# A change to a kernel

A Trainium2 kernel in raw Bass. Each change is traced through the code before it is run; then its result is given, and at the end why.

## The inputs

From the reference program:

~~~python
D_MODEL = 1024
BATCH = 1
SEQ = 512
DEPTH = 2
N_MIXERS = 3
ROPE_THETA = 500000.0
NORM_EPS = 1e-6
BLOCK = 128
NEG_INF = -1e30
SWA_HEADS = 16
SWA_KV_HEADS = 4
SWA_HEAD_DIM = D_MODEL // SWA_HEADS
SWA_GROUP = SWA_HEADS // SWA_KV_HEADS
SWA_WINDOW = 128
SWA_ROT = SWA_HEAD_DIM // 4
RWKV_HEAD_DIM = 64
RWKV_HEADS = D_MODEL // RWKV_HEAD_DIM
RWKV_DECAY_LORA = 64
RWKV_A_LORA = 64
RWKV_GATE_LORA = 160
RWKV_GN_EPS = 64e-5
MLA_HEADS = 16
MLA_NOPE = 64
MLA_ROPE = 32
MLA_V = 64
MLA_Q_LORA = 384
MLA_KV_LORA = 256
FFN_DIM = 2816
CONV_WIDTH = 3
F32 = jnp.float32
DEPTH_2 = 1
N_MEM = 256
A_HEADS = 4
A_HEAD_DIM = 64
A_V_DIM = 2 * A_HEAD_DIM
B_GROUPS = ((128, 1), (512, 4), (2048, 16))
B_HEADS_PER_GROUP = 4
B_HEAD_DIM = 128
C_HEADS = 4
C_HEAD_DIM = 128
N_BRANCHES = 3
BRANCH_WIDTH = 512
D_FF = -(-8 * D_MODEL // (3 * 256)) * 256
Q_BLOCK = 128
EPS = 1e-6
ALIBI_MAX_BIAS = 8.0
A_QK_COLS = A_HEADS * 2 * A_HEAD_DIM
A_V_COLS = A_HEADS * A_V_DIM
D_IN = sum(IN_SIZES)
def setup_inputs(seed=0):
    out = dict(first_inputs(seed))
    for name, value in second_inputs(seed + 1).items():
        if name != "x":
            out[name + "_2"] = value
    return out
def setup_inputs(seed=0):
    import zlib
    import numpy as np
    out = dict(_drawn_inputs(seed))
    spreads = {}
    factors = {'swa_q_gain': 6.419,
     'swa_k_gain': 5.587,
     'swa_sinks': 8.0,
     'rwkv_w1': 4.434,
     'rwkv_w2': 4.402,
     'rwkv_lnx_b': 7.229,
     'norm_mix_2': 4.928,
     'b_gate_2': 8.0,
     'a_q_norm_2': 8.0,
     'a_k_norm_2': 8.0,
     'a_lambda_q2_2': 44.368,
     'a_lambda_k2_2': 200.0,
     'a_subln_2': 29.43,
     'b_q_norm_2': 8.0,
     'b_k_norm_2': 8.0,
     'mem_norm_2': 8.0,
     'c_q_norm_2': 8.0,
     'c_k_norm_2': 8.0,
     'norm_ffn_2': 5.373}
    for name, (base, spread) in spreads.items():
        noise = np.random.default_rng([zlib.crc32(name.encode()), seed]).standard_normal(out[name].shape)
        drawn = base * np.exp(spread * noise) if base else spread * noise
        out[name] = __import__('jax').numpy.asarray(drawn.astype(out[name].dtype))
    for name, factor in factors.items():
        out[name] = (out[name] * factor).astype(out[name].dtype)
    return out
~~~

## The kernel

This version passes the check below. Parts that the changes do not touch are left out, as marked.

~~~python
import math
from contextlib import ExitStack
import numpy as np
import concourse.bass as bass
from concourse import mybir
F32 = mybir.dt.float32
F32R = mybir.dt.float32r
ALU = mybir.AluOpType
ACT = mybir.ActivationFunctionType
AX = mybir.AxisListType
P = 128
T = 512
D = 1024
KT = D // P
TT = T // P
FFN = 2816
FT = FFN // P
N_MEM = 256
# ... lines 19 to 23 left out
C = 64
# ... lines 25 to 57 left out
def constants():
# ... lines 59 to 76 left out
    before, upto = [], []
# ... lines 78 to 81 left out
    after = [np.where(half_ == q, i > t, i < t) for q in range(2)]
# ... lines 83 to 93 left out
    col = np.arange(896)[None, :]
# ... lines 95 to 112 left out
    def inc(self, ins, name):
        assert self.names[self.n % len(self.names)] == name, (name, self.names[self.n % len(self.names)])
        ins.then_inc(self.sem, 1)
        self.n += 1
    def wait(self, eng, j, name):
        eng.wait_ge(self.sem, j * len(self.names) + self.index[name] + 1)
# ... lines 119 to 121 left out
def build(nc, ctx, x_in, mem_in, w_in, vec_in, row_in, const_in, small_in, x_spill, out):
# ... lines 123 to 136 left out
    def at(off, *dims):
        n = int(np.prod(dims))
        assert off + n <= TOTAL, off + n
        v = arena[:, off:off + n]
        if len(dims) == 1:
            return v
        if len(dims) == 2:
            return v.rearrange("p (a b) -> p a b", a=dims[0])
        return v.rearrange("p (a b c) -> p a b c", a=dims[0], b=dims[1])
# ... lines 146 to 211 left out
        for _, n in cut(kts):
# ... lines 213 to 229 left out
        before = [u for u in range(max(0, t - 2 * LIN_BANKS), t) if bank_index(u) == bank_index(t)]
# ... lines 231 to 251 left out
    def unit_list():
        out_ = []
        def add(ph, **k):
# ... lines 255 to 269 left out
    NBUF = 8
# ... lines 271 to 343 left out
    def att(ph):
        return M if ph.startswith("swa") else B
    hn = {}
    nh = 0
    for name, n in [("swa_k", 2), ("swa_q", 8), ("a_q", 4), ("a_k", 4), ("a_o", 4)] + \
            [(f"b_{w}{h}", 3) for h in range(4) for w in "qk"] + [("c_k", 4), ("c_q", 4)]:
        hn[name] = nh
# ... lines 351 to 354 left out
    for name, h0 in hn.items():
# ... lines 356 to 374 left out
    for name in ["swa_k", "swa_q"]:
        for i, t in enumerate(tiles_of[name]):
            release[t] = (swa_normed, hn[name] + i + 1)
# ... lines 378 to 434 left out
    for name, n, source, v0 in [("tok0", 8, None, 0), ("swa_o", 8, None, 0), ("ch0", 8, None, 0), ("hid0", FT, hid_ready, 0),
                                ("xv", 48, xv_ready, 0), ("z", 8, z_ready, 0), ("ch1", 8, None, 0),
                                ("hid1", FT, hid_ready, FT), ("mix", 8, N_H, 8), ("a_o", 4, HN_Q, hn["a_o"]),
# ... lines 438 to 441 left out
    def act_split(act, name, i, src, dst):
# ... lines 443 to 445 left out
        act.activation(dst[0], src((s0 + i) % 2), ACT.Copy).then_inc(act_high, 1)
    def dve_split(dve, name, i, src, dst):
        s0 = SG[name][0]
        dve.wait_ge(act_high, s0 + i + 1)
        dve.tensor_tensor(dst[1], src((s0 + i) % 2), dst[0].bitcast(F32), ALU.subtract).then_inc(act_low, 1)
# ... lines 451 to 463 left out
    R = Mem()
    R.k = at(XAT, KT, T)
    PADDED = at(o, KT, T + 2)
    R.h = PADDED[:, :, 1:T + 1]; R.xx = at(o + KT * (T + 2), KT, T)
    o += 2 * KT * T + 2 * KT
    RAT = o
    R.r = at(o, KT, T); o += KT * T
    R.v = at(o, TT, D); o += TT * D
    W1H = o
    R.w1h = at(o, T); o += T
    R.a1h = at(o, T); o += T
    R.g1h = at(o, 2, T); o += 2 * T
    R.xv = [pair(o, KT, T), pair(o + 2 * KT * T, KT, T)]
    o += 4 * KT * T
    R.stmp = at(o, 2, T); o += 2 * T
    R.vt = at(o, T); o += T
    assert o <= TOTAL, o
    o = BASE
    R.w2 = [at(o + 2 * P * i, 2, P) for i in range(2)]
# ... lines 483 to 486 left out
    assert o <= BASE + 2 * KT * T, o
    o = BASE + 4 * KT * T + 2 * KT + 4 * T
    CORE = o
    R.AR, R.BK = [], []
    for i in range(2):
        R.AR.append([at(o + 1024 * d, NC, 2, C) for d in range(2)]); o += 2048
        R.BK.append([[at(o + 1024 * d + 512 * i_, T) for i_ in range(2)] for d in range(2)]); o += 2048
    R.Y = [[at(o + 1024 * i + 512 * d, TT, 2, C) for d in range(2)] for i in range(2)]; o += 2048
# ... lines 495 to 500 stand in the diff
    R.P4 = at(o, 2, 2, P); o += 512
    R.X = at(o, 2, C); o += P
    R.SA = at(o, 2, C); o += P
    R.S = at(o, 2, C); o += P
    R.sum = at(o, 2, C); o += P
    R.bp, R.zt = at(o, T), at(o + T, T); o += 2 * T
    R.F = [at(o + 16 * i, 2 * NC) for i in range(2)]; o += 32
    R.E, R.cc, R.dd = at(o, 2, NC), at(o + 16, 2, NC), at(o + 32, 2, NC); o += 48
    R.bon = [at(o + 8 * i, 8) for i in range(2)]; o += 16
    R.m8, R.v8 = at(o, 8), at(o + 8, 8); o += 16
# ... lines 511 to 513 left out
    R.g2 = [g2_slot] * (KT - 1) + [at(TMP + 512 * 11, 2, P)]
    R.z = [[nc.alloc_sbuf_tensor_at(f"z_{part}{j}", [P, T], F32R, offset=start + 4 * (a + j * T))[:, :]
            for part, a in (("high", CORE), ("low", RAT))] for j in range(KT)]
# ... lines 517 to 521 left out
    VARIANTS = [("rw_v", 3), ("rw_w1", 1), ("rw_k", 2), ("rw_a1", 4), ("rw_r", 0), ("rw_g1", 5)]
    XV = KT * len(VARIANTS)
    N_KP = 1
    PRE_PE = ["ss", "sw0", "sa0", "sw1", "sa1"]
    PRE_ACT = ["ksq", "rn", "sw0", "sa0", "sw1", "sa1", "er0", "ea0", "ei0", "er1", "ea1", "ei1", "F"]
    PRE_DVE = ["mx", "kkn", "G0", "G1", "AR0", "AR1"]
    PRE_POOL = ["kd0", "kd1", "BK0", "BK1", "kds"]
    BON_PE, BON_DVE = ["sum"], ["rkk", "bon"]
# ... lines 530 to 540 stand in the diff
                (("pre_pe", PRE_PE), ("pre_act", PRE_ACT), ("pre_dve", PRE_DVE), ("pre_pool", PRE_POOL),
                 ("bonus_pe", BON_PE), ("bonus_dve", BON_DVE), ("gate_pe", GATE_PE), ("gate_dve", GATE_DVE),
                 ("post_pe", POST_PE), ("post_act", POST_ACT), ("post_dve", POST_DVE),
                 ("inv_pe", INV_PE), ("inv_act", INV_ACT), ("inv_dve", INV_DVE), ("inv_pool", INV_POOL),
                 ("seq_pe", SEQ_PE), ("seq_act", SEQ_ACT), ("seq_dve", SEQ_DVE))]
    late_piece = pieces_of[tiles_of["rw_o"][0]][0] + SPLITS - 1
    slot_high, slot_low = wsplit[late_piece % SPLITS]
    R.h_high = [slot_high[:, 0:T], slot_high[:, T:2 * T]]
    R.h_low = [nc.alloc_sbuf_tensor_at(f"lora_low{i}", [P, T], F32R, offset=start + 4 * (W1H + i * T))[:, :] for i in range(2)]
    R.w2_high = [slot_low[:, 2 * P * i:2 * P * i + 2 * P].rearrange("p (a b) -> p a b", a=2) for i in range(2)]
    R.w2_low = [nc.alloc_sbuf_tensor_at(f"w2_low{i}", [P, 2 * P], F32R, offset=start + 4 * (BASE + 2 * P * i))[:, :]
                .rearrange("p (a b) -> p a b", a=2) for i in range(2)]
    h_high, h_low = sem("lora_hidden_high"), sem("lora_hidden_low")
    w2_high, w2_low = sem("w2_high"), sem("w2_low")
    ITERS = KT * TT
    PI, PJ, PX, PP = psum[0:2], psum[2:4], psum[4:6], psum[6:8]
    both_x, both_p = (banks[:, 1024 * k:1024 * k + 1024].rearrange("p (h b) -> p h b", h=2) for k in (2, 3))
    hf = lambda i: slice(64 * i, 64 * i + 64)
# ... lines 559 to 565 left out
    def pe_rwkv(pe, tile, two_tiles, turn_values, wait_split):
        rp, ra, rd, rg, bp, bd, tp, td, op, oa, od, p2, a2, d2, g2, pc, ac, dc = steps()
# ... lines 568 to 570 left out
        def lora(j, n, bank):
            d = int(n[2])
            src, i = (R.w1h, 0) if n[:2] == "sw" else (R.a1h, 1)
            if j == 0:
                pe.wait_ge(w2_full[0], 16)
                rp.inc(pe.matmul(bank, R.w2[0][hf(d), i, :], src[hf(d), :], start=True, stop=True), n)
# ... lines 577 to 579 left out
            hi, lo = R.w2_high[j % 2][hf(d), i, :], R.w2_low[j % 2][hf(d), i, :]
            pe.matmul(bank, hi, R.h_high[i][hf(d), :], start=True, stop=False)
            pe.matmul(bank, hi, R.h_low[i][hf(d), :], start=False, stop=False)
            rp.inc(pe.matmul(bank, lo, R.h_high[i][hf(d), :], start=False, stop=True), n)
# ... lines 584 to 588 left out
        def gate(j, bank):
            pe.wait_ge(g2_full, 16 * (j + 1))
            pe.matmul(bank, R.g2[j][:, 0, :], R.g1h[:, 0, :], start=True, stop=False)
            tp.inc(pe.matmul(bank, R.g2[j][0:32, 1, :], R.g1h[0:32, 1, :], start=False, stop=True), "gate")
        def turn_y(j, n, bank):
            od.wait(pe, j, "bp" if n == "bt" else "yn")
            for t in range(TT):
                src = R.bp[:, t * P:(t + 1) * P] if n == "bt" else R.Y[j % 2][0][:, t, :, :].rearrange("p a b -> p (a b)")
                mm = pe.transpose(bank[:, t * P:(t + 1) * P], src, ident)
# ... lines 598 to 609 left out
        def aux_gate(i):
            j = i // TT
            if i % TT == 2 and j >= 2:
                bd.wait(pe, j, "bon")
                gate(j - 2, PP[1])
# ... lines 615 to 628 left out
        def scores(i):
# ... lines 630 to 634 left out
            if i:
                a2.wait(pe, i - 1, "Q2_1")
            for q in range(2):
                for p in range(2):
                    d, ch, n = lane(c, q, p)
                    for h in range(2):
                        mm = pe.matmul(PJ[h][hf(p), C * q:C * q + C], AR[d][hf(h), n, 0, :], BK[d][0][hf(h), C * n:C * n + C],
                                       start=True, stop=True)
            p2.inc(mm, "NT")
            if i:
                d2.wait(pe, i - 1, "U6_1")
            for k in range(2):
                for q in range(2):
                    for p in range(2):
                        d, ch, n = lane(c, q, p)
                        for h in range(2):
# ... lines 651 to 684 stand in the diff
                d2.wait(pe, i, f"U3_{h}")
                lhs = lambda r, q: R.D[r, h, q, :]
# ... lines 687 to 700 stand in the diff
            ch = lane(c, 0, h)[1]
            for k in range(2):
                pe.transpose(PJ[h][:, P * k:P * k + P], R.BK[j % 2][h][k][:, ch * P:(ch + 1) * P], ident)
            v = lambda r, q: R.v[r, lane(c, q, r.start // 64)[1], j * P + C * h:j * P + C * h + C]
            p2.inc(product(PJ[h], 2 * P, lambda r, q: R.AM[i % 2][r, h, q, C:2 * C], v), f"T_{h}")
        def read_state(it, q):
            j, c, st = it // TT, it % TT, 2 * it + q
            if st:
                dc.wait(pe, st - 1, "S")
                ac.wait(pe, st - 1, "Y")
            for k in range(2):
                for p in range(2):
                    d, ch, n = lane(c, q, p)
                    for h in range(2):
                        mm = pe.matmul(PX[h][hf(p), C * k:C * k + C], R.AR[j % 2][d][hf(h), n, k, :], R.S[hf(h), d, :],
                                       start=True, stop=k == 0)
            pc.inc(mm, "R")
        def values(it, c, q, p, h):
            return R.v[hf(p), lane(c, q, p)[1], it // TT * P + C * h:it // TT * P + C * h + C]
        def solve(it, q):
            c, st = it % TT, 2 * it + q
            d2.wait(pe, it, "U6_1")
            dc.wait(pe, st, "X")
            for h in range(2):
                for p in range(2):
                    mm = pe.matmul(PP[0][hf(p), C * h:C * h + C], R.U[it % 2][hf(p), h, q, :], R.X[hf(p), h, :],
                                   start=True, stop=True)
            pc.inc(mm, "SA")
            for h in range(2):
                for p in range(2):
                    pe.matmul(PX[h][hf(p), C:2 * C], R.AM[it % 2][hf(p), h, q, 2 * C:3 * C], values(it, c, q, p, h),
                              start=False, stop=False)
        def advance_state(it, q):
            c, st = it % TT, 2 * it + q
            ac.wait(pe, st, "SA")
            last = c == TT - 1 and q == 1
            for k in (() if last else (1, 0)):
                for h in range(2):
                    for d in range(2):
                        g = d ^ q
                        mm = pe.matmul(PP[d][hf(h), P:P + C], R.TK[it % 2][hf(g), d, P * k + C * h:P * k + C * h + C],
                                       values(it, c, q, g, h) if k else R.SA[hf(g), h, :], start=k == 1, stop=k == 0)
            if not last:
                pc.inc(mm, "S")
            for h in range(2):
                for p in range(2):
                    mm = pe.matmul(PX[h][hf(p), C:2 * C], R.AM[it % 2][hf(p), h, q, 0:C], R.SA[hf(p), h, :],
                                   start=False, stop=True)
                if last and h == 0:
                    pc.inc(mm, "S")
            pc.inc(mm, "Y")
        eye = kview(kp_rw, 2, "eye64")
# ... lines 753 to 766 left out
        for i, (name, _) in enumerate(VARIANTS):
# ... lines 768 to 778 left out
        pe.wait_ge(kp_full, 16 * N_KP)
        for i in range(ITERS + 1):
            off, seq = i < ITERS, i > 0
            if off:
                scores(i)
            if seq:
                read_state(i - 1, 0)
            if i == ITERS:
# ... lines 787 to 801 stand in the diff
            if off:
                tokens(i, 0)
                tokens(i, 1)
                grow(i, 0, 4)
                grow(i, 1, 4)
            if seq:
                read_state(i - 1, 1)
            if i == ITERS:
# ... lines 810 to 825 stand in the diff
            if seq:
                advance_state(i - 1, 1)
        turn_y(KT - 1, "bt", psum[7])
        z_split = lambda kt: R.z[kt]
        def z_ready(kt):
            if kt == KT - 2:
                turn_y(KT - 1, "yt", psum[6])
            wait_split(pe, "z", kt)
# ... lines 834 to 836 left out
    def act_rwkv(act, link, copy_tiles):
# ... lines 838 to 857 left out
        rp, ra, rd, rg, bp, bd, tp, td, op, oa, od, p2, a2, d2, g2, pc, ac, dc = steps()
# ... lines 859 to 910 left out
        for i, (name, _) in enumerate(VARIANTS):
# ... lines 912 to 948 left out
        for i in range(ITERS + 1):
            off, seq = i < ITERS, i > 0
            j, c = i // TT, i % TT
            more = j + 1 < KT
            def ev(name, h, dst, n):
                p2.wait(act, i, f"{name}_{h}")
                a2.inc(act.activation(dst, PJ[h][:, 0:n], ACT.Copy), f"{name}_{h}")
# ... lines 956 to 958 left out
            def outputs(q):
                it = i - 1
                pc.wait(act, 2 * it + q, "Y")
                for p in range(2):
                    d, ch, n = lane(it % TT, q, p)
                    o_ = act.activation(R.Y[it // TT % 2][d][hf(p), ch, :, :], both_x[hf(p), :, C:2 * C], ACT.Copy)
                ac.inc(o_, "Y")
            flat = lambda v: v.rearrange("p a b -> p (a b)")
            if off:
# ... lines 968 to 977 left out
                for h in range(2):
                    ev("S1", h, flat(R.P2[:, h, :, :]), 256)
# ... lines 980 to 982 left out
            if seq:
                solved(0)
            if off:
                for h in range(2):
                    ev("S2", h, flat(R.P4[:, h, :, :]), 256)
                if c == 3 and more:
                    factor(j + 1, "er1")
                for h in range(2):
                    ev("S3", h, flat(R.D[:, h, :, :]), P)
# ... lines 992 to 995 left out
            if seq:
                outputs(0)
            if off:
# ... lines 999 to 1014 left out
                for h in range(2):
                    ev("Q1", h, flat(R.P2[:, h, :, :]), 256)
# ... lines 1017 to 1020 left out
            if seq:
                solved(1)
            if off:
                for h in range(2):
                    ev("Q2", h, flat(R.P2[:, h, :, :]), 256)
# ... lines 1026 to 1029 left out
            if seq:
# ... lines 1031 to 1043 left out
    def pool_rwkv(pool, advance, advance_tiles, load_back):
        rp, ra, rd, rg, bp, bd, tp, td, op, oa, od, p2, a2, d2, g2, pc, ac, dc = steps()
        def load_w2(j):
            pool.dma_start(R.w2[j % 2], small_in[:, 0:2 * D].rearrange("p (a b) -> p a b", a=2)[:, :, j * P:(j + 1) * P]) \
                .then_inc(w2_full[j % 2], 16)
        def load_g2(j):
            pool.dma_start(R.g2[j], small_in[:, 2 * D:4 * D].rearrange("p (a b) -> p a b", a=2)[:, :, j * P:(j + 1) * P]) \
                .then_inc(g2_full, 16)
        eye = kview(kp_rw, 2, "eye64")
        pl = linker(pool, sem("pool_core"))
        def k_a(j, d):
# ... lines 1055 to 1058 left out
            pl(pool.tensor_scalar(kdd[d], sa[d], vcol("k_a", j), omka[:, j:j + 1], ALU.mult, ALU.add))
# ... lines 1060 to 1066 left out
        def k_sum(j):
            rg.wait(pool, j, "BK1")
            rg.inc(pool.tensor_tensor(kdd[0], kdd[0], kdd[1], ALU.add), "kds")
        for name, _ in VARIANTS[:4]:
# ... lines 1071 to 1092 left out
            pool.wait_ge(w2_high, j)
            pool.tensor_tensor(flat(R.w2_low[j % 2]), flat(R.w2[j % 2]), flat(R.w2_high[j % 2]).bitcast(F32), ALU.subtract) \
                .then_inc(w2_low, 1)
        for i in range(ITERS):
            j, c = i // TT, i % TT
            more = j + 1 < KT
            if c == 0 and j + 2 < KT:
                rp.wait(pool, j, "sa1")
# ... lines 1101 to 1106 stand in the diff
                k_sum(j)
            if i == 0:
                hidden_low(0)
                second_low(1)
                hidden_low(1)
            if i == TT:
                advance_tiles(tiles_of["rw_g1"][0:1])
            if c == 0 and j == KT - 1:
                rd.wait(pool, j, "AR1")
                load_back()
            if c == 0 and j >= 3:
                tp.wait(pool, j - 3, "gate")
                load_g2(j - 2)
            if c == 3 and j == KT - 1:
                tp.wait(pool, j - 2, "gate")
# ... lines 1122 to 1137 left out
    def dve_rwkv(dve, link, move_values):
        h, s = R.h, R.xx
        link(dve.memset(PADDED[:, :, 0:T + 2:T + 1], 0.0))
        link(dve.tensor_scalar(omv, vec[:, VEC["mu"] + 24:VEC["mu"] + 32], -1.0, 1.0, ALU.mult, ALU.add))
        link(dve.tensor_scalar(hmv, vec[:, VEC["mu"] + 24:VEC["mu"] + 32], 0.5, None, ALU.mult))
        dve.wait_ge(N_RS, NORMS.index("tok1") + 1)
        def normed(kt):
# ... lines 1145 to 1147 left out
            link(dve.tensor_tensor(s[:, kt, :], PADDED[:, kt, 0:T], PADDED[:, kt, 2:T + 2], ALU.add))
        def low(n_):
            dve_split(dve, "xv", n_, lambda p: R.stmp[:, p, :], R.xv[n_ // KT % 2][n_ % KT])
        for i, (name, mu) in enumerate(VARIANTS):
            for kt in range(KT):
                n_ = KT * i + kt
                to = R.stmp[:, (SG["xv"][0] + n_) % 2, :]
                if i == 0:
                    normed(kt)
                    dve.wait_ge(kept_ready, kt + 1)
                    dve.scalar_tensor_tensor(to, s[:, kt, :], hmv[:, kt:kt + 1], to, ALU.mult, ALU.add).then_inc(xv_ready, 1)
                else:
# ... lines 1160 to 1162 left out
                    dve.scalar_tensor_tensor(to, s[:, kt, :], vcol("mu", 8 * mu + kt), h[:, kt, :],
                                             ALU.mult, ALU.add).then_inc(xv_ready, 1)
# ... lines 1165 to 1171 left out
        rp, ra, rd, rg, bp, bd, tp, td, op, oa, od, p2, a2, d2, g2, pc, ac, dc = steps()
# ... lines 1173 to 1187 left out
        def decay_sums(j, d):
# ... lines 1189 to 1193 left out
            link(dve.tensor_tensor_scan(G[d], reset, sw[d], 0.0, ALU.mult, ALU.add))
        def chunk_sums(j, d):
            g = c8(G[d])
            link(dve.tensor_copy(R.cc[:, d, :], g[:, :, C // 2 - 1]))
            link(dve.tensor_tensor(R.dd[:, d, :], g[:, :, C - 1], R.cc[:, d, :], ALU.subtract))
            to = slice(0, NC - 1) if d == 0 else slice(1, NC)
            link(dve.tensor_tensor(R.E[:, d, to], R.dd[:, d, 0:NC - 1], R.cc[:, d, 1:NC], ALU.add))
        def centre(j, d):
            g = c8(G[d])
            link(dve.tensor_tensor(g, g, R.cc[:, d, :].unsqueeze(2).to_broadcast([P, NC, C]), ALU.subtract))
# ... lines 1204 to 1216 left out
        def z_gate(j, bank):
            od.wait(dve, j, "y")
            tp.wait(dve, j, "gate")
# ... lines 1220 to 1223 left out
        bc = lambda v: v.unsqueeze(2).to_broadcast([P, 8, 64])
        def y_bonus(j):
            v4 = R.v[:, :, j * P:(j + 1) * P].rearrange("p t (h d) -> p t h d", h=2)
            b4 = R.bon[j % 2].rearrange("p (t h) -> p t h", t=TT).unsqueeze(3).to_broadcast([P, TT, 2, 64])
            bd.wait(dve, j, "bon")
            od.inc(dve.tensor_tensor(R.bp.rearrange("p (t h d) -> p t h d", t=TT, h=2), v4, b4, ALU.mult), "bp")
        def y_mean(j):
            ac.wait(dve, 2 * (TT * j + TT - 1) + 1, "Y")
            od.inc(dve.tensor_tensor(y8(j, 0), y8(j, 0), y8(j, 1), ALU.add), "ysum")
            od.wait(dve, j, "ysum")
        def y_average(j):
            link(dve.tensor_reduce(R.m8, y8(j, 0), AX.X, ALU.add))
# ... lines 1236 to 1240 left out
        def y_var(j):
            od.inc(dve.tensor_reduce(R.v8, y8(j, 1), AX.X, ALU.add), "var")
# ... lines 1243 to 1245 left out
        def y_out(j, bank):
            op.wait(dve, j, "yt")
            oa.wait(dve, j, "zt")
            od.inc(dve.scalar_tensor_tensor(R.r[:, j, :], bank, vcol("lnx_w", j), R.zt, ALU.mult, ALU.add), "y")
# ... lines 1250 to 1265 left out
        link(dve.memset(R.S, 0.0))
# ... lines 1267 to 1321 left out
        for i in range(ITERS + 1):
            off, seq = i < ITERS, i > 0
            j, c = i // TT, i % TT
            more = j + 1 < KT
            def add_u(s):
                for h in range(2):
                    p2.wait(dve, i, f"U{s}_{h}")
# ... lines 1329 to 1334 left out
            def new_state(q):
# ... lines 1336 to 1340 left out
                pc.wait(dve, st, "S")
# ... lines 1342 to 1344 left out
                dc.inc(dve.tensor_tensor(R.S, R.sum, f, ALU.mult), "S")
            if off:
                p2.wait(dve, i, "NT")
# ... lines 1348 to 1350 left out
                p2.wait(dve, i, "A")
                four = [PI[h].rearrange("p (q b) -> p q b", q=2) for h in range(2)]
                for h in range(2):
                    d2.inc(dve.tensor_tensor(R.D[:, h, :, :], four[h][:, :, 0:C], diag, ALU.mult), f"D_{h}")
            if seq:
                add_values(0)
            if off:
                for h in range(2):
                    d2.inc(dve.tensor_tensor(R.AM[i % 2][:, h, :, :], four[h][:, :, C:4 * C], lanes, ALU.mult), f"M_{h}")
# ... lines 1360 to 1363 left out
            if seq:
# ... lines 1365 to 1369 left out
            if seq:
# ... lines 1371 to 1377 left out
            if seq:
# ... lines 1379 to 1396 left out
    def _(sp):
# ... lines 1398 to 1408 left out
        def double_keys(i):
            sp.wait_ge(HN_OUT, hn["swa_k"] + i + 1)
# ... lines 1411 to 1414 left out
        for n, (off_, w) in enumerate(pieces):
# ... lines 1416 to 1429 left out
            if 0 <= H < hn["swa_q"] + KT:
# ... lines 1431 to 1439 left out
    def _(pe):
        def tile(t, rhs, gate=None, mid=None, at_=None, part=None):
            k0, k1 = part or (0, kts_of[t])
            assert part is None or len(pieces_of[t]) == 1
            if k0 == 0:
                wait_bank(pe, t)
            for p, (b0, n) in zip(pieces_of[t], cut(kts_of[t])):
                if k0 == 0:
                    pe.wait_ge(w_low, p + 1)
                hi, lo = wsplit[p % SPLITS]
                for b in range(n):
                    kt = b0 + b
                    if not k0 <= kt < k1:
                        continue
                    if gate:
                        gate(kt)
                    x = rhs(kt)
                    dst = bank_of(t)[:, 0:x[0].shape[-1]]
                    c = slice(b * P, (b + 1) * P)
                    pe.matmul(dst, hi[:, c], x[0], start=kt == 0, stop=False)
                    pe.matmul(dst, hi[:, c], x[1], start=False, stop=False)
                    mm = pe.matmul(dst, lo[:, c], x[0], start=False, stop=kt == kts_of[t] - 1)
                    if b == n - 1:
                        mm.then_inc(piece_done, 1)
                    if mid and kt == (at_ or kts_of[t] // 2):
                        mid()
        def fm(name, rhs, gate=None, mid=None):
            for k, t in enumerate(tiles_of[name]):
                tile(t, rhs, None if k else gate, None if k else mid)
        def two_tiles(t, rhs, gate):
# ... lines 1470 to 1473 left out
            for kt in range(KT):
                gate(kt)
# ... lines 1476 to 1484 left out
        def head_sum(H, group, width, ph):
# ... lines 1486 to 1489 left out
            if H in (0, hn["a_q"]):
# ... lines 1491 to 1493 left out
        def turn_values(name, f, src):
# ... lines 1495 to 1501 left out
            for q in range(src.shape[-1] // P):
                mm = pe.transpose(psum[6 + v % 2][:, q * P:(q + 1) * P], src[:, q * P:(q + 1) * P], ident)
# ... lines 1504 to 1508 left out
        def project(names, rhs, gate=None, first=None):
            seq = [(name, f, t, N_MEM if name in ("c_k", "c_v") else T) for name in names
                   for f, t in enumerate(tiles_of[name])]
            def small(i):
                if i == 0 and first:
                    first()
                if 1 <= i <= len(seq):
                    name, f, _, width = seq[i - 1]
                    ph = name.split("_")[0]
                    if name in hn:
# ... lines 1519 to 1527 stand in the diff
                fill("c", 0, 3)
            small(len(seq))
            if seq[-1][0] == "c_q":
                fill("c", 3, 4)
        def norm(name, width=T):
            n = NORMS.index(name)
            pe.wait_ge(N_ACC, (KT - 1) * (n + 1))
# ... lines 1535 to 1537 left out
        def attend(ph):
            us = units[ph]
            L = LAG[ph]
            A = att(ph)
            def scores(U):
                u, q, h, c, g = U["u"], U["qb"], U["h"], U["c"], U["g"]
                if u >= 3:
                    pe.wait_ge(AT_P if ph == "c" else AT_M, u - 2)
                ks = slice(U["lo"] * P, (U["lo"] + U["n"]) * P)
                qs = slice(q * P, (q + 1) * P)
                if ph == "c":
                    lhs, rhs = B.cq[:, h, qs], B.ck[:, h, ks]
                elif g == 0:
                    lhs, rhs = B.bq[:, 0, qs], B.bk[:, 0, ks]
# ... lines 1552 to 1555 left out
                pe.matmul(psum[2 + u % 3][:, 0:U["n"] * P], lhs, rhs, start=True, stop=True).then_inc(AT_S, 1)
            def turn(U):
                u = U["u"]
# ... lines 1559 to 1561 left out
                for b in range(U["n"]):
                    mm = pe.transpose(psum[5 + u % 2][:, b * P:(b + 1) * P], A.score[:, u % NBUF, b * P:(b + 1) * P], ident)
                mm.then_inc(AT_PT, 1)
            def pv(U):
                u, h = U["u"], U["h"]
                pe.wait_ge(AT_C, u + 1)
                if U["first"] and U["G"] >= 1:
                    pe.wait_ge(AT_D, U["G"])
                for b in range(U["n"]):
                    kb = U["lo"] + b
                    if ph == "c":
                        v = B.cv[:, kb, h * P:(h + 1) * P]
                    elif U["g"] == 0:
                        v = B.bv[:, kb, 0:P]
                    else:
                        v = B.bv[:, U["qb"], (b + 1) * P:(b + 2) * P]
                    mm = pe.matmul(psum[7][:, 0:v.shape[-1]], A.pts[:, u % 2, b * P:(b + 1) * P], v,
                                   start=U["first"] and b == 0, stop=U["last"] and b == U["n"] - 1)
                mm.then_inc(AT_V, 1)
            last = {"c": "c_q"}.get(ph, f"b_k{ph[-1]}")
            pe.wait_ge(HN_Q, hn[last] + len(tiles_of[last]))
# ... lines 1583 to 1598 left out
        def attend_swa():
            pe.wait_ge(k_doubled, 64)
            lin_banks_left("swa_v")
            for s in range(len(PAIRS) + 4):
                if s < len(PAIRS):
                    i, qb, lo, n = PAIRS[s]
                    if qb == 0:
                        pe.wait_ge(HN_OUT, hn["swa_q"] + i + 1)
# ... lines 1607 to 1637 left out
        def attend_diff():
            pe.wait_ge(HN_Q, hn["a_k"] + 4)
# ... lines 1640 to 1675 left out
        def turn_out(name, src, n):
            for f in range(n):
                for q in range(TT):
                    mm = pe.transpose(psum[OUT_BANKS[name][f]][:, q * P:(q + 1) * P], src(f, q), ident)
                mm.then_inc(turned, 1)
        def out_sum(f):
            H = hn["a_o"] + f
# ... lines 1683 to 1688 left out
        def ffn(L):
            name = ("ch0", "ch1", "ffn")[L]
            fm(f"up{L}", h_split, gate=lambda kt: wait_split(pe, name, kt), mid=lambda: norm(name))
            fm(f"down{L}", lambda kt: F.hid[kt], gate=lambda kt: wait_split(pe, f"hid{L}", kt))
# ... lines 1693 to 1698 left out
        project(["swa_k", "swa_q", "swa_v"], lambda name: h_split, gate=lambda kt: wait_split(pe, "tok0", kt), first=first_norm)
        attend_swa()
        fm("swa_o", lambda kt: M.o[kt], gate=lambda kt: wait_split(pe, "swa_o", kt))
# ... lines 1702 to 1706 left out
        project(["a_q", "a_k", "a_v"], lambda name: h_split, gate=lambda kt: wait_split(pe, "mix", kt))
# ... lines 1708 to 1735 left out
        project(["c_k", "c_v", "c_q"], lambda name: h_split if name == "c_q" else (lambda kt: B.memn[kt]),
                gate=lambda kt: wait_split(pe, "mem", kt))
# ... lines 1738 to 1741 left out
        fm("out", lambda kt: B.mixed[kt], gate=lambda kt: wait_split(pe, "mixed", kt))
        ffn(2)
    @block.scalar
    def _(act):
# ... lines 1746 to 1777 left out
        def copy_tiles(name, dst, func=ACT.Copy, only=None, buffers=2, ahead=True):
            for k, t in enumerate(tiles_of[name]):
# ... lines 1780 to 1787 left out
                src = bank_of(t)[0:m, 0:d.shape[-1]]
                if name.startswith("b_v"):
                    d, src = in_classes(d), by_class(src)
                act.activation(d, src, func).then_inc(copied, 1)
                if ahead:
                    advance(t)
        def square(name, j, src, width=T):
            n = NORMS.index(name)
            if name != "mem":
                act.wait_ge(x_ready, NXB[name] + j + 1)
            if j >= 2:
                act.wait_ge(N_ACC, (KT - 1) * n + j - 1)
            elif j == 0:
                act.wait_ge(N_ACC, (KT - 1) * n)
            else:
                act.wait_ge(N_ST, n)
            act.activation(M.nsq[:, j % 2, 0:width], src[:, j, :], ACT.Square).then_inc(N_SQ, 1)
# ... lines 1805 to 1828 left out
        def attend(ph):
            us = units[ph]
            L = LAG[ph]
            A = att(ph)
            for s in range(len(us) + L + 1):
                if 0 <= s - L < len(us):
                    U = us[s - L]
# ... lines 1836 to 1844 left out
                if s < len(us) and us[s]["last"]:
                    U = us[s]
                    act.wait_ge(AT_N, U["G"] + 1)
                    nm = negm[:, U["G"] % 4:U["G"] % 4 + 1]
                    for V in [w for w in us if w["G"] == U["G"]]:
                        v, w = V["u"], V["n"] * P
                        if ph == "c":
                            if v >= NBUF:
                                act.wait_ge(AT_PT, v - NBUF + 1)
                            src = psum[2 + v % 3][:, 0:w]
                        else:
                            src = A.score[:, v % NBUF, 0:w]
# ... lines 1857 to 1910 left out
        def ffn(L):
            norm(("ch0", "ch1", "ffn")[L], to=F.rs)
            for n, t in enumerate(tiles_of[f"up{L}"]):
# ... lines 1914 to 1916 left out
                if L < 2:
# ... lines 1918 to 1920 left out
                    col = L * 132 + 44 + g * FT + i
# ... lines 1922 to 2040 left out
    def _(pool):
        link = linker(pool, pool_chain)
        def add_square(name, j, width=T):
# ... lines 2044 to 2054 left out
            else:
                pool.wait_ge(N_ACC, i)
                pool.tensor_tensor(a, a, s, ALU.add).then_inc(N_ACC, 1)
# ... lines 2058 to 2072 left out
        def add_first(j):
            pool.wait_ge(x_odd if j % 2 else x_even, j // 2 + 1)
            if j == 1:
                pool.tensor_tensor(M.nacc, M.score[:, 0, :], M.score[:, 1, :], ALU.add).then_inc(N_ACC, 2)
            else:
                pool.wait_ge(N_ACC, j)
                pool.tensor_tensor(M.nacc, M.nacc, M.score[:, j, :], ALU.add).then_inc(N_ACC, 1)
# ... lines 2080 to 2133 left out
    def _(dve):
        link = linker(dve, dve_chain)
        def norm(name, src=xT, dst=None, tmp=None, width=T):
# ... lines 2137 to 2149 left out
        def swa_heads():
# ... lines 2151 to 2166 left out
            def sines(H):
# ... lines 2168 to 2170 left out
                if H >= nk:
                    dve.tensor_tensor(M.q[:, H - nk, :], pm, tw, ALU.add).then_inc(HN_OUT, 1)
                    return
                dve.tensor_tensor(M.k[0:64, 2 * H, :], pm[0:64], tw[0:64], ALU.add)
                dve.tensor_tensor(M.k[64:128, 2 * H + 1, :], pm[64:128], tw[64:128], ALU.add).then_inc(HN_OUT, 1)
# ... lines 2176 to 2185 left out
            last = len(tiles) - 1
# ... lines 2187 to 2200 left out
        def hn_tiles(name, n, gain, dst, width=T, src=None, after=None):
            h0 = hn[name]
            s = att(name)
            for i in range(n):
                H = h0 + i
                if s is B and name != "a_o":
                    dve.wait_ge(HN_HIGH, H + 1 - (4 if H > hn["a_o"] else 0))
# ... lines 2208 to 2221 left out
        def move_values(name, dst, only=None):
# ... lines 2223 to 2241 left out
        def add_x(name, scaled=None):
            for k, t in enumerate(tiles_of[name]):
                wait_tile(dve, t)
                dve.tensor_tensor(xT[:, k, :], bank_of(t)[:, :], xT[:, k, :], ALU.add).then_inc(x_ready, 1)
# ... lines 2246 to 2249 left out
        def attend(ph):
            us = units[ph]
            L = LAG[ph]
            A = att(ph)
            if ph != "c":
                dve.wait_ge(bias_ready, 4 + 3 * (int(ph[-1]) + 1))
            for s in range(len(us) + L + 2):
                r = s - L - 2
                if 0 <= r < len(us) and us[r]["last"]:
                    U = us[r]
# ... lines 2260 to 2270 left out
                if s < len(us):
                    U = us[s]
# ... lines 2273 to 2278 left out
                    else:
# ... lines 2280 to 2283 left out
                        dve.tensor_tensor_reduce(out=A.score[:, u % NBUF, 0:w], in0=bank, in1=bias, scale=1.0,
                                                 scalar=3 * NEG, op0=ALU.add, op1=ALU.max, accum_out=mx).then_inc(AT_M, 1)
# ... lines 2286 to 2293 left out
        def attend_swa(last_sines):
            band = kview(kp_swa, 1, "band")
            for s in range(len(PAIRS) + 7):
                if s == 3:
                    last_sines()
                if s < len(PAIRS):
# ... lines 2300 to 2313 left out
                    dve.scalar_tensor_tensor(two_of(sinkm, s % 2), sink, -1.0, nm, ALU.mult, ALU.add).then_inc(SW_N, 1)
# ... lines 2315 to 2329 left out
        def attend_diff():
            dve.wait_ge(bias_ready, 4)
            for s in range(len(DIFFS) + 6):
# ... lines 2333 to 2353 left out
                if 0 <= r < len(DIFFS):
# ... lines 2355 to 2362 left out
                    dve.scalar_tensor_tensor(first, second, dn[:, r % 4:r % 4 + 1], first, ALU.mult, ALU.add).then_inc(DA_L, 1)
        def ffn(L):
# ... lines 2365 to 2367 left out
            def taps(n):
# ... lines 2369 to 2373 left out
                dve.scalar_tensor_tensor(a[:, 0:T - 1], b[:, 1:T], vcol("conv_w", L * 132 + 88 + g * FT + i),
                                         a[:, 0:T - 1], ALU.mult, ALU.add).then_inc(conv_done, 1)
            def product(i):
                dve_free(dve, f"hid{L}", i)
                if L < 2:
                    dve.wait_ge(conv_done, 44 * L + 2 * i + 2)
                    dve.wait_ge(sem("silu"), FT * L + i + 1)
                    a, b = F.sg[:, (FT * L + i) % 2, :], F.acc[:, (44 * L + 2 * i + 1) % 4, :]
                else:
                    dve.wait_ge(glu_gate, i + 1)
                    dve.wait_ge(up_scaled, 44 * L + 2 * i + 2)
                    a, b = F.sg[:, i % 2, :], F.up[:, 1, :]
                dve.tensor_tensor(F.stmp[:, (SG[f"hid{L}"][0] + i) % 2, :], a, b, ALU.mult).then_inc(hid_ready, 1)
                if i:
                    low(i - 1)
# ... lines 2389 to 2424 left out
        dve.tensor_scalar(omka, vec[:, VEC["k_a"]:VEC["k_a"] + 8], -1.0, 1.0, ALU.mult, ALU.add).then_inc(setup_done, 1)
# ... lines 2426 to 2437 left out
        for i in range(2):
            a = ROW_LAM + 128 * i
            dve.tensor_tensor_reduce(out=tiny[:, 128:192], in0=rows[:, a:a + 64], in1=rows[:, a + 64:a + 128], scale=1.0,
                                     scalar=0.0, op0=ALU.mult, op1=ALU.add, accum_out=lamt[:, i:i + 1]).then_inc(sem("lam_dot"), 1)
# ... lines 2442 to 2451 left out
        def mix(b):
            def low(f):
                dve_split(dve, "mixed", f, lambda p: B.stmp[:, p, :], B.mixed[f])
            for f in range(KT):
# ... lines 2456 to 2462 left out
                else:
# ... lines 2464 to 2467 left out
                    dve.tensor_tensor(d, B.mix[:, f, :], B.tmp, ALU.add).then_inc(mix_done, 1)
# ... lines 2469 to 2512 left out
    both = lambda n: np.concatenate([a[n][0][0], a[n][0][1]], axis=1)
# ... lines 2514 to 2542 left out
def _vectors(a):
    col = lambda v: np.asarray(v).reshape(-1, P).T
    two = lambda v: np.concatenate([v, v])[:, None]
# ... lines 2546 to 2556 left out
def kernel(**inputs):
# ... lines 2558 to 2561 left out
    small = np.zeros((P, 4 * D), np.float32)
# ... lines 2563 to 2580 left out
~~~

## The check

Each version is built for the chip and then run in the instruction-level simulator with its race detector on. The run must end, and the outputs must be finite and agree with the reference within bounds. A version can fail by a data race, a semaphore race, a deadlock, NaN or inf, wrong values, a read of memory that it has not written, or a refusal by the build. The simulator fills memory that was never written with NaN and refuses most reads of bytes that still belong to an earlier tile. The race detector takes semaphore waits and drains, with what follows from them, as order. Queue order serves between TensorE's matmuls and transposes, except in the row-tile case below; on another engine it does not order a compute instruction's write after an earlier compute instruction's read, whatever the distance. It also counts as data races, when nothing orders them, two engines on one PSUM bank and 32-partition quadrant, reads included; two matmuls from different row tiles of one tiling mode into one bank and quadrant; and two Pool instructions in which different Q7 cores both read or both write the same 16 partitions, the cores being counted from each operand's start partition. A wait on an engine's compute instruction covers its earlier compute instructions. Most reads of SBUF or PSUM bytes last written under another tensor's name are refused, padding included.

## Change 1, to the kernel above

~~~diff
--- before.py
+++ after.py
@@ -495,6 +495,7 @@
     R.AM = [at(o + 768 * i, 2, 2, 3 * C) for i in range(2)]; o += 2 * 768
     R.TK = [at(o + 768 * i, 2, 384) for i in range(2)]; o += 2 * 768
     R.U = [at(o + 256 * i, 2, 2, C) for i in range(2)]; o += 512
+    R.UX = at(o, 2, C); o += P
     R.D = at(o, 2, 2, C); o += 256
     R.NM = at(o, 2, 3, P); o += 768
     R.P2 = at(o, 2, 2, P); o += 512
@@ -530,11 +531,11 @@
     GATE_PE, GATE_DVE = ["gate"], ["z"]
     POST_PE, POST_ACT, POST_DVE = ["bt", "yt"], ["rstd", "zt"], ["bp", "ysum", "var", "yn", "y"]
     two = lambda *s: [f"{n}_{h}" for n in s for h in range(2)]
-    INV_PE = ["NT", "A"] + two("S1") + ["S2_0", "U2_0", "S2_1", "U2_1", "S3_0", "U3_0", "S3_1", "U3_1"] + \
+    INV_PE = ["NT", "A"] + two("S1") + ["S2_0", "S2_1", "U2_0", "U2_1", "S3_0", "U3_0", "S3_1", "U3_1"] + \
         two("T", "U4", "Q1", "U5", "Q2", "U6")
     INV_ACT = two("S1", "S2", "S3", "T", "Q1", "Q2")
     INV_DVE = two("DT", "D", "M", "U2", "U3", "U4", "U5", "U6")
-    INV_POOL = two("U1")
+    INV_POOL = ["U1_0", "UX", "U1_1"]
     SEQ_PE, SEQ_ACT, SEQ_DVE = ["R", "SA", "S", "Y"], ["SA", "Y"], ["X", "S"]
     def steps():
         return [Steps(sem("core_" + n), l) for n, l in
@@ -651,34 +652,46 @@
                             mm = pe.matmul(PI[h][hf(p), 256 * q + P * k:256 * q + P * k + P], BK[d][k][hf(h), C * n:C * n + C],
                                            AR[d][hf(h), n, :, :].rearrange("p a b -> p (a b)"), start=True, stop=True)
             p2.inc(mm, "A")
-        def product(bank, col, lhs, rhs):
+        def product(bank, col, lhs, rhs, flip=0):
             for q in range(2):
                 for p in range(2):
-                    mm = pe.matmul(bank[hf(p), col + C * q:col + C * q + C], lhs(hf(p), q), rhs(hf(p), q), start=True, stop=True)
+                    mm = pe.matmul(bank[hf(p ^ flip), col + C * q:col + C * q + C], lhs(hf(p), q), rhs(hf(p), q), start=True, stop=True)
             return mm
+        def both_heads(into, col, lhs, rhs):
+            last = [None, None]
+            for q in range(2):
+                for p in range(2):
+                    for h in range(2):
+                        last[h] = pe.matmul(into[h][hf(p ^ h), col + C * q:col + C * q + C], lhs(hf(p), h, q), rhs(hf(p), h, q),
+                                            start=True, stop=True)
+            return last
         def half_of(buf, h, k):
             return lambda r, q: buf[r, h, k, C * q:C * q + C]
-        def square(i, h, s):
+        def halves_of(buf, k):
+            return lambda r, h, q: buf[r, h, k, C * q:C * q + C]
+        def square(i, s):
             if s == 1:
-                d2.wait(pe, i, f"D_{h}")
-                m, mt = (lambda r, q: R.D[r, h, q, :]), half_of(R.NM, h, 0)
+                d2.wait(pe, i, "D_1")
+                m, mt = (lambda r, h, q: R.D[r, h, q, :]), halves_of(R.NM, 0)
             else:
-                a2.wait(pe, i, f"S{s - 1}_{h}")
-                src = R.P2 if s == 2 else R.P4
-                m, mt = half_of(src, h, 0), half_of(src, h, 1)
-            if s < 3:
-                product(PJ[h], 0, mt, m)
-                mm = product(PJ[h], P, m, mt)
-            else:
-                mm = product(PJ[h], 0, m, mt)
-            p2.inc(mm, f"S{s}_{h}")
+                a2.wait(pe, i, "S1_1")
+                m, mt = halves_of(R.P2, 0), halves_of(R.P2, 1)
+            both_heads(PJ, 0, mt, m)
+            mm = both_heads(PJ, P, m, mt)
+            for h in range(2):
+                p2.inc(mm[h], f"S{s}_{h}")
+        def last_square(i, h):
+            a2.wait(pe, i, f"S2_{h}")
+            p2.inc(product(PJ[h], 0, half_of(R.P4, h, 0), half_of(R.P4, h, 1)), f"S3_{h}")
+        def first_grow(i):
+            d2.wait(pe, i, "M_1")
+            g2.wait(pe, i, "U1_1")
+            mm = both_heads(PI, 0, halves_of(R.P2, 1), lambda r, h, q: R.UX[r, q, :] if h else R.U[i % 2][r, 0, q, :])
+            for h in range(2):
+                p2.inc(mm[h], f"U2_{h}")
         def grow(i, h, s):
             u = lambda r, q: R.U[i % 2][r, h, q, :]
-            if s == 2:
-                d2.wait(pe, i, f"M_{h}")
-                g2.wait(pe, i, f"U1_{h}")
-                lhs = half_of(R.P2, h, 1)
-            elif s == 3:
+            if s == 3:
                 d2.wait(pe, i, f"U2_{h}")
                 lhs = half_of(R.P4, h, 1)
             elif s == 4:
@@ -687,14 +700,16 @@
             else:
                 a2.wait(pe, i, f"Q{s - 4}_{h}")
                 lhs, u = half_of(R.P2, h, 1), half_of(R.P2, h, 0)
-            p2.inc(product(PI[h], 0, lhs, u), f"U{s}_{h}")
-        def merge(i, h, m):
-            u = lambda r, q: R.U[i % 2][r, h, q, :]
+            p2.inc(product(PI[h], 0, lhs, u, flip=h if s > 4 else 0), f"U{s}_{h}")
+        def merge(i, m):
+            u = lambda r, h, q: R.U[i % 2][r, h, q, :]
             if m == 1:
-                a2.wait(pe, i, f"T_{h}")
-            d2.wait(pe, i, f"U{m + 3}_{h}")
-            product(PJ[h], 0, half_of(R.NM, h, m), u)
-            p2.inc(product(PJ[h], P, u, lambda r, q: eye[r, :]), f"Q{m}_{h}")
+                a2.wait(pe, i, "T_1")
+            d2.wait(pe, i, f"U{m + 3}_1")
+            both_heads(PJ, 0, halves_of(R.NM, m), u)
+            mm = both_heads(PJ, P, u, lambda r, h, q: eye[r, :])
+            for h in range(2):
+                p2.inc(mm[h], f"Q{m}_{h}")
         def tokens(i, h):
             j, c = i // TT, i % TT
             a2.wait(pe, i, f"S3_{h}")
@@ -787,15 +802,15 @@
                 gate(KT - 2, psum[2])
             if off:
                 aux(i, 0)
-                square(i, 0, 1)
-                square(i, 1, 1)
+                square(i, 1)
             if seq:
                 solve(i - 1, 0)
             if off:
-                for s in (2, 3):
-                    for h in range(2):
-                        square(i, h, s)
-                        grow(i, h, s)
+                square(i, 2)
+                first_grow(i)
+                for h in range(2):
+                    last_square(i, h)
+                    grow(i, h, 3)
                 aux_left(i, 0)
             if seq:
                 advance_state(i - 1, 0)
@@ -810,16 +825,14 @@
                 gate(KT - 1, psum[3])
             if off:
                 aux(i, 1)
-                for h in range(2):
-                    merge(i, h, 1)
+                merge(i, 1)
                 for h in range(2):
                     grow(i, h, 5)
                 aux_gate(i)
             if seq:
                 solve(i - 1, 1)
             if off:
-                for h in range(2):
-                    merge(i, h, 2)
+                merge(i, 2)
                 for h in range(2):
                     grow(i, h, 6)
                 aux_left(i, 1)
@@ -1101,6 +1114,13 @@
                 load_w2(j + 2)
             for h in range(2):
                 d2.wait(pool, i, f"D_{h}")
+                if h:
+                    g2.wait(pool, i, "U1_0")
+                    for p in range(2):
+                        u_ = pool.tensor_tensor(R.UX[hf(1 - p), :, :], R.D[hf(p), 1, :, :],
+                                                eye[hf(p), :].unsqueeze(1).to_broadcast([C, 2, C]), ALU.add)
+                    g2.inc(u_, "UX")
+                    g2.wait(pool, i, "UX")
                 g2.inc(pool.tensor_tensor(R.U[i % 2][:, h, :, :], R.D[:, h, :, :],
                                           eye.unsqueeze(1).to_broadcast([P, 2, C]), ALU.add), f"U1_{h}")
             if c == 0:
@@ -1519,9 +1539,15 @@
                         head_sum(hn[name] + f, {"swa": M.blk_r, "a": blk_r}.get(ph, ones_r), width, ph)
                     else:
                         turn_values(name, f, att(ph).pts[:, (VT[name][0] + f) % 2, 0:width])
+            def small_at(i):
+                if i and seq[i][0].startswith("swa"):
+                    return 5
+                if i and seq[i - 1][0] in hn and seq[i - 1][0][0] in "ab":
+                    return 2
+                return None
             for i, (name, f, t, _) in enumerate(seq):
                 if t not in following.values():
-                    tile(t, rhs(name), gate if i == 0 else None, lambda: small(i), 5 if name.startswith("swa") and i else None)
+                    tile(t, rhs(name), gate if i == 0 else None, lambda: small(i), small_at(i))
             if seq[-1][0].startswith("b_v"):
                 fill("b" + seq[-1][0][-1], 0, 2)
             if seq[-1][0] == "c_q":
~~~

### Trace

1. Hunks, in order.
- `R.UX = at(o, 2, C); o += P`: a new 128-float slot per partition; `R.D` and later slots shift by 512 bytes.
- Lists: INV_PE moves `S2_1` ahead of `U2_0`; INV_POOL becomes `U1_0, UX, U1_1`.
- PE helpers: `product` gains `flip`; `both_heads` interleaves heads and writes `hf(p ^ h)`; `square`, `last_square`, `first_grow`, `grow` and `merge` touch PJ (psum 2,3), PI (psum 0,1), P2, P4, NM, U, UX and semaphores p2, a2, d2, g2.
- Two hunks change the PE loop's call order.
- Pool: two half-partition adds into UX, plus waits on `U1_0` and `UX`.
- `project`: `small_at` sets the tile index at which `small` runs.

2. Step names against issue order. `square(i, 1)` posts S1_0, S1_1; `square(i, 2)` posts S2_0, S2_1; `first_grow` posts U2_0, U2_1; the h loop then gives S3_0, U3_0, S3_1, U3_1. The rest is T, U4, Q1 (merge 1), U5, Q2, U6, both heads each. This equals the new INV_PE exactly, so the assert in `Steps.inc` holds. On Pool, h=0 posts U1_0, then UX is posted, then U1_1. No mismatch.

3. Which lane sits in which half? For h=1, S1 reads `R.D[hf(p)]` and NM in native halves and writes PJ[1] at `hf(p ^ 1)`. ACT copies all 128 partitions into P2, so P2[hf(0),1] holds lane 1. `square(i, 2)` reads that swapped P2 and swaps again: P4 is native. `last_square` has no flip, so D is native after S3. `grow` 3 and 4 use native P4, D and U. `merge` reads native NM and U and writes swapped, for both column blocks, so P2 is again swapped for h=1. `grow` 5 and 6 take both operands from P2 and use `flip=h`, landing native in PI[1]. Consistent.

4. U2 for h=1: does a native U meet a swapped P2? The left operand is P2[hf(p),1,1], lane 1-p. The right operand is `R.UX[r, q, :]`, and Pool writes `R.UX[hf(1 - p)]` from `R.D[hf(p), 1]` plus `eye`, so UX[hf(p)] is lane 1-p. The output goes to `hf(p ^ 1)`, lane 1-p's native half. The native U is still made by U1_1 for DVE's later add. Values agree.

5. Row tiles. Within `both_heads`, row tile p writes bank h only at `hf(p ^ h)`, so each bank and quadrant sees one row tile; the second call adds columns with the same mapping. Orientation changes need a semaphore path:
- scores (row tile h, any half) to S1 in PJ: `d2.wait(pe, i, "D_1")`; DVE waited `p2` for NT and A before D.
- S1_1 to S2_1: both row tile p to `hf(1-p)`, and S1_1's copy is awaited.
- S2_1 to S3_1, flipped to native: `a2.wait(pe, i, f"S2_{h}")`.
- T to Q1: `a2.wait(pe, i, "T_1")`.
- Q1 to Q2: `grow` 5 waits Q1 for both heads.
- Q2 to the next scores: `a2.wait(pe, i - 1, "Q2_1")`.
- PI: A to U2 by M_1; U2 to U3 by `U2_{h}`; U3 to U4 by `U3_{h}`; U4_1 to U5 in merge 1; U5_1 to U6 in merge 2; U6 to the next scores by U6_1.
Each consumer had waited on the matmul, so all are ordered.

6. Can a reader meet PE in a bank? S1_0 sits on `last[0]`, the final write to PJ[0]; the only matmul after it writes PJ[1]. The same holds for S2, U2 and Q. The Trainium skill's TensorE page says matmuls complete in program order, so that post covers all earlier ones. `last_square(i, 0)` writes PJ[0] while ACT may read PJ[1], a different bank. `first_grow` writes both PI banks only after M_1, DVE's last read of the A scores there.

7. Write-after-read in SBUF. S1 copies into P2 follow p2 S1, issued after the previous iteration's `grow` 6. Q1 copies follow S2 and `first_grow`. S2 copies into P4 follow the previous `grow` 3. S3 overwrites D after p2 S3_h, behind `g2.wait(pe, i, "U1_1")`, which covers Pool's UX and U1 reads of D. DVE's U2_0 add starts after the last read of U head 0; the remaining matmul reads UX. Pool rewrites UX after D_1 of i, after p2 A of i, after `first_grow` of i-1. All ordered.

8. Pool cores. The Trainium skill's GPSIMD page warns that consecutive Pool instructions are no barrier between cores. Counting from operand starts, the p=0 add writes partitions 64-79 by core 0, while U1_0 writes them by core 4: a suspected pair. `g2.wait(pool, i, "U1_0")` precedes it. The p=1 add reads D 64-79 by core 0 and U1_1 reads it by core 4: `g2.wait(pool, i, "UX")` separates them and covers the p=0 add too. Between the two adds, reads are halves 0-63 and 64-127 and writes 64-127 and 0-63: no shared read or write chunk. Neighbours outside are separated by the same two waits. Shapes: all three operands are [64, 2, 64], SBUF only, starts 0 or 64. Legal.

9. First read of UX: `first_grow` waits U1_1, posted after UX, and both halves and both q are filled through the arena name. For i=0, 16 and 31 the waits carry i, and the Pool loop covers every ITERS. The i=ITERS trip has `off` false and skips all this.

10. Deadlock from merged waits? `first_grow` now needs M_1 instead of M_0 for head 0. DVE before M_1 does `add_values(0)`, which needs pc R, issued in `read_state(i - 1, 0)` before S1. ACT's `solved(0)` needs SA, issued before S2; PE's S2 wait is only S1_1. Pool's U1_1 needs D_1 and its own posts. Merge 1 needs T_1 and U4_1, both from work already issued. No cycle in the printed lines; some DVE lines between M and the adds are left out.

11. `project`: `small` for a and b head tiles moves from kt 4 to kt 2 of the next tile. Does anything post between? `tile` posts only `mm.then_inc(piece_done, 1)` at a piece's end. The split slot is addressed up to 2*T = 1024 columns, room for eight 128-column blocks, consistent with one piece for kts 8. Then nothing is posted between kt 2 and 4, so `head_sum` can wait on nothing new. `small(i)` with `seq[i - 1][0] in hn` only calls `head_sum`. The accumulating tile is in its own bank; `cut` and `head_sum`'s bank waits are left out.

12. Space: growth is 512 bytes and the total cannot be formed. `z_high` starts at CORE and spans 4096 floats, inside the unshifted AR/BK area, so that alias is unchanged.

13. Weighing: no fault found. The riskiest access is Pool's crossed write of UX beside full-partition adds, closed by `g2.wait(pool, i, "UX")` and the wait on U1_0; next are the flipped row tiles in PJ and PI, closed by the waits in step 5. Remaining doubt lies in the unseen space total and head-sum lines. The forecast is a pass.

Verdict before the run: it passes the check (chance of passing: 88 in 100).

### Result

The version passed the check.

## Why change 1 passed

A near version failed with a data race:

~~~text
RaceCondition: Serialization hazard (Pool instruction with Q7 core 4 writing SBUF partitions 64-79 then Pool instruction with Q7 core 0 writing SBUF partitions 64-79): the earlier instruction is Pool instruction #159 and engine Pool is only synchronized with Pool instructions through #155 when the current instruction issues; two Q7 cores both reading, or both writing, the same 16 SBUF partitions at the same time can corrupt data and hang the Pool engine (seen on trn2 hardware). Make the Pool engine wait for the earlier instruction's completion before it issues the current one.
Earlier instruction:
[cut]
~~~

From that version to this one:

~~~diff
--- before.py
+++ after.py
@@ -1116,8 +1116,10 @@
                 d2.wait(pool, i, f"D_{h}")
                 if h:
+                    g2.wait(pool, i, "U1_0")
                     for p in range(2):
                         u_ = pool.tensor_tensor(R.UX[hf(1 - p), :, :], R.D[hf(p), 1, :, :],
                                                 eye[hf(p), :].unsqueeze(1).to_broadcast([C, 2, C]), ALU.add)
                     g2.inc(u_, "UX")
+                    g2.wait(pool, i, "UX")
                 g2.inc(pool.tensor_tensor(R.U[i % 2][:, h, :, :], R.D[:, h, :, :],
                                           eye.unsqueeze(1).to_broadcast([P, 2, C]), ALU.add), f"U1_{h}")
~~~

The easiest place to break was the Pool branch for head 1. `U1_0` is an add over all 128 partitions, so its core 4 writes partitions 64-79. The first crossed add writes `R.UX[hf(1 - p), :, :]` with p=0, an operand that starts at 64, so its core 0 writes 64-79. The buffers differ, but the rule in the check and in the message goes by cores and 16-partition groups, not addresses.

`g2.wait(pool, i, "U1_0")` separates the two. The near version lacks it, and its message has exactly this shape: core 4 writing 64-79, then core 0. Instruction #159 is likely `U1_0` and the later one the p=0 add; the printed part names neither.

`g2.wait(pool, i, "UX")` guards the other side. The full-width `U1_1` would write 64-79 with core 4 after the p=0 add's core 0, and would read `R.D` there with core 4 after the p=1 add's core 0. No run of a version lacking only this wait is shown. The two half adds need no wait between them: their reads are disjoint, and so are their writes.

On the TensorE side, `both_heads` sends row tile p to `hf(p ^ h)`. The changes of orientation that follow sit behind waits such as `a2.wait(pe, i, f"S2_{h}")` and `d2.wait(pe, i, f"U2_{h}")`.

On a chip. No chip run of this version is shown, and a pass in the simulator leaves that open.

The trace in hindsight. The forecast was right. Step 8 decided it: it named the core 4 and core 0 writes to 64-79 and the wait on `U1_0` that parts them, which matches the near version's message. It also found the core 0 and core 4 reads of D that the `UX` wait separates.



Step 10 rested on the body of `add_values`, which is left out. Step 11 rested on the unprinted `cut` and the unprinted lines of `head_sum`, and step 12 could not form the space total. The pass settles these doubts for the simulator: no deadlock, no fault from running `small` at kt 2, and room for the 512 added bytes per partition.

To carry over. When a Pool instruction on half the partitions, starting at 64, is put between full-width Pool instructions, count the Q7 cores from each operand's start and check for a completion wait on both sides, even where the buffers differ.
